# A change to a kernel

A Trainium2 kernel in Tile. Each change is traced through the code before it is run; then its result is given, and at the end why.

## The inputs

From the reference program:

~~~python
D_MODEL = 1024
BATCH = 1
SEQ = 256
DEPTH = 2
GRID_W = 64
CTX_LEN = 256
HEAD_DIM = 64
N_HEADS_A = 8
N_KV_A = 2
N_HEADS_B = 8
N_KV_B = 2
G_A = N_HEADS_A // N_KV_A
G_B = N_HEADS_B // N_KV_B
QA = N_HEADS_A * HEAD_DIM
KVA = N_KV_A * HEAD_DIM
QB = N_HEADS_B * HEAD_DIM
KVB = N_KV_B * HEAD_DIM
IN_PROJ_WIDTH = QA + 2 * KVA + QB + 2 * KVB
IN_SPLITS = (QA, QA + KVA, QA + 2 * KVA, QA + 2 * KVA + QB, QA + 2 * KVA + QB + KVB)
MIX_OUT_WIDTH = QA + QB
WINDOW = 128
Q_BLOCK = 128
ROPE_THETA = 10000.0
ATTN_SCALE = HEAD_DIM ** -0.5
CONV_WIDTH = 3
D_FF = 2816
N_EXPERTS = 8
TOP_K = 2
D_FF_EXPERT = 3584
N_ADA = 6
EPS = 1e-6
N_ATTN_LAYERS = (DEPTH + 1) // 2
N_CONV_LAYERS = DEPTH // 2
kernel_name = 'hybrid_dit_gqa_window_shortconv_moe'
_drawn_inputs = setup_inputs
def setup_inputs(seed: int = 0) -> dict:
    key = jax.random.key(seed)
    ks = jax.random.split(key, 25)
    f32 = jnp.float32
    D = D_MODEL
    NE, NO = N_ATTN_LAYERS, N_CONV_LAYERS
    def nrm(k, shape, scale):
        return jax.random.normal(k, shape, f32) * scale
    return {
        'x': nrm(ks[0], (BATCH, SEQ, D), 1.0),
        'c': nrm(ks[1], (BATCH, D), 1.0),
        'ctx': nrm(ks[2], (BATCH, CTX_LEN, D), 1.0),
        'c_ctx': nrm(ks[3], (D,), 1.0),
        'ada_w': nrm(ks[4], (DEPTH, D, N_ADA * D), 0.5 * D ** -0.5),
        'ada_b': nrm(ks[5], (DEPTH, N_ADA * D), 0.01),
        'norm1_g': 1.0 + nrm(ks[6], (DEPTH, D), 0.05),
        'norm2_g': 1.0 + nrm(ks[7], (DEPTH, D), 0.05),
        'attn_w_in': nrm(ks[8], (NE, D, IN_PROJ_WIDTH), D ** -0.5),
        'attn_w_out': nrm(ks[9], (NE, MIX_OUT_WIDTH, D), MIX_OUT_WIDTH ** -0.5),
        'qnorm_a': 1.0 + nrm(ks[10], (NE, HEAD_DIM), 0.05),
        'knorm_a': 1.0 + nrm(ks[11], (NE, HEAD_DIM), 0.05),
        'qnorm_b': 1.0 + nrm(ks[12], (NE, HEAD_DIM), 0.05),
        'knorm_b': 1.0 + nrm(ks[13], (NE, HEAD_DIM), 0.05),
        'sink_b': nrm(ks[14], (NE, N_HEADS_B), 0.5),
        'ffn_w_gate': nrm(ks[15], (NE, D, D_FF), D ** -0.5),
        'ffn_w_up': nrm(ks[16], (NE, D, D_FF), D ** -0.5),
        'ffn_w_down': nrm(ks[17], (NE, D_FF, D), D_FF ** -0.5),
        'conv_w_in': nrm(ks[18], (NO, D, 3 * D), D ** -0.5),
        'conv_w': nrm(ks[19], (NO, CONV_WIDTH, D), CONV_WIDTH ** -0.5),
        'conv_w_out': nrm(ks[20], (NO, D, D), D ** -0.5),
        'router_w': nrm(ks[21], (NO, D, N_EXPERTS), D ** -0.5),
        'moe_w_gate': nrm(ks[22], (NO, N_EXPERTS, D, D_FF_EXPERT), D ** -0.5),
        'moe_w_up': nrm(ks[23], (NO, N_EXPERTS, D, D_FF_EXPERT), D ** -0.5),
        'moe_w_down': nrm(ks[24], (NO, N_EXPERTS, D_FF_EXPERT, D), D_FF_EXPERT ** -0.5),
    }
def setup_inputs(seed=0):
    import zlib
    import numpy as np
    out = dict(_drawn_inputs(seed))
    spreads = {}
    factors = {'qnorm_a': 8.0, 'knorm_a': 8.0, 'qnorm_b': 8.0, 'knorm_b': 8.0, 'sink_b': 8.0}
    for name, (base, spread) in spreads.items():
        noise = np.random.default_rng([zlib.crc32(name.encode()), seed]).standard_normal(out[name].shape)
        drawn = base * np.exp(spread * noise) if base else spread * noise
        out[name] = jnp.asarray(drawn.astype(out[name].dtype))
    for name, factor in factors.items():
        out[name] = (out[name] * factor).astype(out[name].dtype)
    return out
~~~

## The kernel

This version passes the check below. Parts that the changes do not touch are left out, as marked.

~~~python
from contextlib import ExitStack
import numpy as np
import concourse.bass as bass
import concourse.tile as tile
from concourse import mybir
F32 = mybir.dt.float32
F32R = mybir.dt.float32r
I32 = mybir.dt.int32
AF = mybir.ActivationFunctionType
OP = mybir.AluOpType
AX = mybir.AxisListType
D = 1024
KD = D // 128
S = 256
NT = S // 128
NE = 8
FC = 512
NFC = 3584 // FC
NG = 2816 // 256
EPS = 1e-6
NEG = -1e30
V_C, V_CC, V_N1, V_N2, V_AB, V_CW, V_R = 0, 1, (2, 4), (3, 5), (6, 12), 18, 21
C_TRI, C_M0, C_M1, C_IO, C_COS, C_SIN, C_NSIN, C_LT8, C_END = (0, 128, 256, 384, 512, 576, 640, 704, 768)
def trunk(ctx, tc, i, out, dbg=None):
# ... lines 25 to 27 left out
    def pool(name, bufs, space=None, side="left"):
        kw = {"space": space} if space else {"side": side}
        return tc.tile_pool(name=name, bufs=bufs, reuse_waits="tile", **kw)
    PS = bass.MemoryType.PSUM
    const = ctx.enter_context(pool("const", 1))
    small = ctx.enter_context(pool("small", 2))
    raw1 = ctx.enter_context(pool("raw1", 5))
    cur = {}
    def acc():
        return cur["acc"].tile([128, 512], F32, name="acc")
    def pm():
        return cur["pm"].tile([128, 512], F32, name="pm")
    def dump(name, ap):
        if name in dbg:
            sp.dma_start(dbg[name], ap)
    raws = [(raw1, 5)]
    turn = [0]
    def load(src, n=2048):
        order = [p for p, b in raws for _ in range(b)]
        p = order[turn[0] % len(order)]
        turn[0] += 1
        t = p.tile([128, 2048], F32, name="raw")
        sp.dma_start(t[:, :n], src)
        return t
    def parts(r, p):
        hi = p.tile([128, 1024], F32R, name="hi")
        lo = p.tile([128, 1024], F32R, name="lo")
        act.activation(hi, r, AF.Copy)
        dve.tensor_sub(lo, r, hi.bitcast(F32))
        return hi, lo
# ... lines 58 to 70 left out
    LEAD = 7
    FIRST = 4 + 3 * NG + 16
    extra = {}
    ready, at, used = {}, [0, None], [0]
    def feed(upto):
        while at[0] <= min(upto, 2 * len(order) - 1):
            u, h = divmod(at[0], 2)
            if h == 0:
                if u in extra:
                    at[1] = extra.pop(u)()
                    sp.dma_start(at[1], order[u])
                else:
                    at[1] = load(order[u])
            ready[at[0]] = parts(at[1][:, h * 1024:(h + 1) * 1024], cur["early"] if at[0] < 4 else cur["split"])
            at[0] += 1
    def take(lead=LEAD):
        feed(used[0] + lead)
        used[0] += 1
        return ready.pop(used[0] - 1)
    vec = const.tile([128, 29, 8], F32, name="vec")
    cid = const.tile([128, 130], F32, name="cid")
    cst = const.tile([128, C_END], F32, name="cst")
    x = const.tile([128, NT, D], F32, name="x")
    ident, sel = cid[:, 0:128], cid[:, 128:130]
    iota = cst[:, C_IO:C_IO + 128]
    epsd = const.tile([128, 1], F32, name="epsd")
    eps64 = const.tile([128, 1], F32, name="eps64")
    one = const.tile([128, 1], F32, name="one")
    spad = const.tile([128, KD, 32], F32, name="spad")
    ada = [const.tile([128, 6, KD, 2], F32, name=f"ada{l}") for l in range(2)]
    amod = {(l, n): const.tile([128, KD, 2], F32, name=f"amod{l}{n}") for l in range(2) for n in range(2)}
    def modulate(l, n, ks=slice(0, KD)):
        w = ks.stop - ks.start
        g = vec[:, (V_N1 if n == 0 else V_N2)[l], ks]
        r = 1 if l else 2
        dve.scalar_tensor_tensor(amod[l, n][:, ks, 0:r], ada[l][:, 3 * n + 1, ks, 0:r], 1.0,
                                 g[:, :, None].to_broadcast([128, w, r]), op0=OP.add, op1=OP.mult)
    pending = [(8 + 4 * (w - 2) + j, 0, w, j) for w in range(2, 6) for j in range(4)]
    pending += [(24 + 4 * w + j, 1, w, j) for w in range(6) for j in range(4)]
    def ada_sum(raw, ps):
        raw = raw.rearrange("p (k c) -> p k c", k=KD)
        for h in range(2):
            for q in range(4):
                kk = h * 4 + q
                pe.matmul(ps[q * 32:(q + 1) * 32, 0:256], spad[:, kk, :], raw[:, kk, :],
                          start=(h == 0), stop=(h == 1), tile_position=(0, q * 32))
    def ada_copy(ps):
        sb = small.tile([128, 256], F32, name="adasb")
        act.copy(sb, ps[:, 0:256])
        return sb
    def ada_turn(ps, sb):
        for m in range(2):
            pe.matmul(ps[:, 2 * m:2 * m + 2], sb[:, m * 128:(m + 1) * 128], sel, start=True, stop=True)
    def ada_add(ps, l, ws, k0):
        if len(ws) == 2:
            dst, bias = ada[l][:, ws[0]:ws[1] + 1, k0, :], vec[:, V_AB[l] + ws[0]:V_AB[l] + ws[1] + 1, k0]
        else:
            dst, bias = ada[l][:, ws[0], k0:k0 + 2, :], vec[:, V_AB[l] + ws[0], k0:k0 + 2]
        dve.tensor_add(dst, ps[:, 0:4].rearrange("p (m r) -> p m r", m=2), bias[:, :, None].to_broadcast([128, 2, 2]))
    class Unit:
        def __init__(self, n=0):
            self.idx, self.l, self.w, self.j = pending.pop(n)
            self.raw = load(i["ada_w"][self.idx])
        def sum(self, ps):
            self.ps = ps
            ada_sum(self.raw, ps)
        def copy(self):
            self.sb = ada_copy(self.ps)
        def turn(self):
            ada_turn(self.ps, self.sb)
        def finish(self):
            self.turn()
            self.add()
        def add(self):
            ada_add(self.ps, self.l, (self.w,), 2 * self.j)
            if self.j == 3 and self.w in (1, 4):
                modulate(self.l, (self.w - 1) // 3)
    quick = {}
    def ada_vector():
        idx, l, w, j = pending.pop(0)
        raw = load(i["ada_w"][idx]).rearrange("p (k c) -> p k c", k=KD)
        if j == 0:
            quick["a"] = ph.tile([128, 4, 256], F32, name="adav", bufs=1)
        a = quick["a"][:, j]
        dve.tensor_scalar(a, raw[:, 0], spad[:, 0, 0:1], None, op0=OP.mult)
        for k in range(1, KD):
            dve.scalar_tensor_tensor(a, raw[:, k], spad[:, k, 0:1], a, op0=OP.mult, op1=OP.add)
        quick["n"] = (l, w, j + 1)
    def ada_vector_turn():
        l, w, n = quick["n"]
        ps = pm()
        for m in range(2 * n):
            c = slice((m % 2) * 128, (m % 2) * 128 + 128)
            pe.matmul(ps[:, m:m + 1], quick["a"][:, m // 2, c], one, start=True, stop=True)
        dve.tensor_add(ada[l][:, w, 0:2 * n, 0], ps[:, 0:2 * n], vec[:, V_AB[l] + w, 0:2 * n])
        if w in (1, 4):
            modulate(l, (w - 1) // 3)
    def gate_rows(l, w, hs=(0, 1), g=None):
        g = g or cur["gate"].tile([128, D], F32, name="g")
        for h in hs:
            ps = pm()
            for k in range(4):
                pe.transpose(ps[:, k * 128:(k + 1) * 128],
                             ada[l][:, w, 4 * h + k, 0:1].to_broadcast([128, 128]), ident)
            act.copy(g[:, h * 512:(h + 1) * 512], ps)
        return g
    def root(st, ss):
        if ss.shape[1] == 2:
            dve.tensor_add(ss[:, 0:1], ss[:, 0:1], ss[:, 1:2])
        act.activation(st, ss[:, 0:1], AF.Sqrt, bias=epsd, scale=1.0 / D)
        dve.reciprocal(st, st)
    def halves(w):
        return [[p[:, 512 * h:512 * h + 512] for h in range(2)] for p in w]
    def mac(ps, hh, hl, wh, wl, first, last):
        for j, p in enumerate(ps):
            pe.matmul(p, hh, wh[j], start=first, stop=False)
        for j, p in enumerate(ps):
            pe.matmul(p, hh, wl[j], start=False, stop=False)
        for j, p in enumerate(ps):
            pe.matmul(p, hl, wh[j], start=False, stop=last)
# ... lines 191 to 195 left out
    xT = pX.enter_context(pool("xt", 1)).tile([128, KD, 512], F32, name="xT")
    vv = att.tile([128, 4, 256], F32, name="vv")
    rows = att.tile([128, 264], F32, name="rows")
    T1 = att.tile([128, NT, 4, 2, 32], F32, name="T1")
    T2 = att.tile([128, NT, 4, 2, 32], F32, name="T2")
    rq = att.tile([128, NT, 16], F32, name="rq")
    nsk = att.tile([128, 8], F32, name="nsk")
# ... lines 203 to 206 left out
    pa2 = pA2.enter_context(pool("pa2", 2))
    cur["acc"] = pP.enter_context(pool("accA", 6, PS))
    cur["pm"] = pP.enter_context(pool("pmA", 2, PS))
    hh = pa.tile([128, KD, S], F32R, name="hh")
    hl = pa.tile([128, KD, S], F32R, name="hl")
    qh_ = pa.tile([128, KD, 1024], F32R, name="qh_")
    ql_ = pa.tile([128, KD, 1024], F32R, name="ql_")
    class Row:
        pass
    def fetch(s, t):
        if s:
            r = pa2.tile([128, D], F32, name="xh")
            sp.dma_start(r, i["ctx"][t * 128:(t + 1) * 128, :])
            return r
        sp.dma_start(x[:, t], i["x"][t * 128:(t + 1) * 128, :])
        return x[:, t]
    def normed(src, s):
        dst = src if s else pa2.tile([128, D], F32, name="xh")
        ss = small.tile([128, 2], F32, name="ss")
        for h in range(2):
            c = slice(512 * h, 512 * h + 512)
            act.activation(xT[:, 2 * h:2 * h + 2, 256:512], src[:, c].rearrange("p (a b) -> p a b", a=2), AF.Square,
                           accum_out=ss[:, h:h + 1])
        st = small.tile([128, 1], F32, name="st")
        root(st, ss)
        dve.tensor_scalar(dst, src, st, None, op0=OP.mult)
        return dst
    def turned_rows(xh, s, t, g, ps):
        for k in range(4):
            kk = 4 * g + k
            pe.transpose(ps[:, k * 128:(k + 1) * 128], xh[:, kk * 128:(kk + 1) * 128], ident)
        dst = xT[:, 4 * g:4 * g + 4, s * 256 + t * 128:s * 256 + t * 128 + 128]
        (act.copy if t else dve.tensor_copy)(dst, ps.rearrange("p (k c) -> p k c", k=4))
    def modulated(k, s):
        c = slice(s * 256, (s + 1) * 256)
        full = pa2.tile([128, 256], F32, name="full")
        if s:
            dh, dl = (pa2.tile([128, 256], F32R, name=n, bufs=4) for n in ("ch", "cl"))
        else:
            dh, dl = hh[:, k], hl[:, k]
        a, b = amod[0, 0][:, k, s:s + 1], ada[0][:, 0, k, s:s + 1]
        act.activation(dh, xT[:, k, c], AF.Identity, scale=a, bias=b)
        dve.tensor_scalar(full, xT[:, k, c], a, b, op0=OP.mult, op1=OP.add)
        dve.tensor_sub(dl, full, dh.bitcast(F32))
        return dh, dl
    def w_in_parts(k, raw):
        kvh, kvl = (pa2.tile([128, 512], F32R, name=n, bufs=4) for n in ("kvh", "kvl"))
        act.activation(kvh, raw[:, 1024:1536], AF.Copy)
        act.activation(qh_[:, k], raw[:, 0:1024], AF.Copy)
        dve.tensor_sub(kvl, raw[:, 1024:1536], kvh.bitcast(F32))
        dve.tensor_sub(ql_[:, k], raw[:, 0:1024], qh_[:, k].bitcast(F32))
        return kvh, kvl
# ... lines 259 to 270 left out
    warm = small.tile([128, 1], F32, name="warm", bufs=1)
    act.activation(warm, epsd, AF.Sqrt)
    kvacc = [acc() for _ in range(2)]
    q0 = [acc() for _ in range(2)]
    kvacc += [acc() for _ in range(2)]
    hc, kv = {}, {}
    class Shift:
        def __init__(self, k, ps):
            self.k, self.ps = k, ps
            ada_sum(ada_raw[k], self.ps)
            self.sb = ada_copy(self.ps)
        def finish(self):
            ada_turn(self.ps, self.sb)
            ada_add(self.ps, 0, (0, 1), self.k)
            modulate(0, 0, slice(self.k, self.k + 1))
            modulated(self.k, 0)
    def keys(k, t):
        if t < 2:
            c = slice(t * 128, (t + 1) * 128)
            a, b = hh[:, k, c], hl[:, k, c]
        else:
            c = slice((t - 2) * 128, (t - 1) * 128)
            a, b = (p[:, c] for p in hc[k])
        mac([kvacc[t]], a, b, [kv[k][0]], [kv[k][1]], k == 0, k == KD - 1)
    def queries(ps, k, t, g=slice(0, 2)):
        c = slice(t * 128, (t + 1) * 128)
        w = [h[g] for h in halves((qh_[:, k], ql_[:, k]))]
        mac(ps, hh[:, k, c], hl[:, k, c], *w, k == 0, k == KD - 1)
    xh = [normed(src[0, t], 0) for t in range(NT)]
    step = Shift(0, kvacc[2])
    for g in range(2):
        for t in range(NT):
            turned_rows(xh[t], 0, t, g, pm())
        if g == 0:
            step.finish()
    kv[0] = w_in_parts(0, in_raw[0])
    step = Shift(1, kvacc[3])
    LAG = 2
    for k in range(KD):
# ... lines 310 to 319 left out
        if k == 0:
            src.update({(1, t): fetch(1, t) for t in range(NT)})
            step.finish()
        keys(k, 0)
        if k == KD - 1:
# ... lines 325 to 336 left out
        if k + 2 < KD:
            step.finish()
        if k >= LAG:
            keys(k - LAG, 3)
# ... lines 341 to 356 left out
    def rope(dst, src, t, g, n, tmp):
        t1 = T1[:, t, g].rearrange("p g e c -> p g (e c)")
        dve.tensor_mul(dst, src, t1[:, :, None, :].to_broadcast([128, *n, 64]))
        for e in range(2):
            dve.tensor_mul(tmp[:, :, :, e * 32:(e + 1) * 32], src[:, :, :, (1 - e) * 32:(2 - e) * 32],
                           T2[:, t, g, e][:, :, None, :].to_broadcast([128, *n, 32]))
        dve.tensor_add(dst, dst, tmp)
    pB = ExitStack()
    pb = pB.enter_context(pool("pb", 1))
    sqs = [hk.tile([128, 1024], F32, name="sq")] * 2
    qf = {(0, 1): xT[:, 4], (1, 0): xT[:, 6], (1, 1): xT[:, 7]}
    kTh = pb.tile([128, 4, 512], F32R, name="kTh")
    kTl = pb.tile([128, 4, 512], F32R, name="kTl")
    qT = {0: pb.tile([128, 16, 128], F32R, name="qT0")}
    class Keys:
        def __init__(self, s):
            self.s = s
            self.psum = kvacc[2 * s:2 * s + 2]
            self.sq = hk.tile([128, 2, 4, 64], F32, name="kj", bufs=2)
            for m in range(2):
                act.activation(self.sq[:, m].rearrange("p h c -> p (h c)"), self.psum[m][:, 0:256], AF.Square)
        def sums(self):
            self.ss = hk.tile([128, 8], F32, name="kss", bufs=2)
            dve.reduce_sum(self.ss, self.sq.rearrange("p m h c -> p (m h) c"), axis=AX.X)
            act.activation(self.ss, self.ss, AF.Sqrt, bias=epsd, scale=1.0 / 64)
        def values(self):
            for m in range(2):
                act.copy(vv[:, 2 - 2 * self.s + m], self.psum[m][:, 256:512])
        def heads(self):
            dve.reciprocal(self.ss, self.ss)
            kn = hk.tile([128, 2, 4, 64], F32, name="kn")
            tmp = hk.tile([128, 4, 64], F32, name="kt")
# ... lines 389 to 403 left out
        def turn(self, m, banks):
            kc = 2 - 2 * self.s + m
            for e, dst in enumerate((kTh, kTl)):
                for h in range(4):
                    pe.transpose(banks[e][:, h * 128:(h + 1) * 128],
                                 self.ks[:, e, 4 * m + h].rearrange("p d c -> p (d c)"), ident)
                (dve.tensor_copy if e else act.copy)(dst[:, :, kc * 128:(kc + 1) * 128],
                                                     banks[e].rearrange("p (k c) -> p k c", k=4))
    def query_squares(srcs, t, g0=0):
        for g, src in enumerate(srcs, g0):
            act.activation(sqs[t][:, 512 * g:512 * g + 512], src, AF.Square)
    def query_sums(t, g):
        dve.reduce_sum(rq[:, t, 8 * g:8 * g + 8], sqs[t][:, 512 * g:512 * g + 512].rearrange("p (h c) -> p h c", c=64),
                       axis=AX.X)
    def query_root(t):
        act.activation(rq[:, t], rq[:, t], AF.Sqrt, bias=eps64, scale=1.0)
        dve.reciprocal(rq[:, t], rq[:, t])
    class Heads:
        def __init__(self, src, t, g):
            self.t, self.g = t, g
            self.src = src.rearrange("p (h c) -> p h c", c=64)
            self.qr = pb.tile([128, 8, 64], F32, name="qr")
            self.tmp = pb.tile([128, 8, 64], F32, name="qj")
            self.qs = pb.tile([128, 8, 2, 64], F32R, name="qs")
        def half(self, e):
            dve.tensor_mul(self.tmp[:, :, e * 32:(e + 1) * 32], self.src[:, :, (1 - e) * 32:(2 - e) * 32],
                           T2[:, self.t, self.g, e][:, None, :].to_broadcast([128, 8, 32]))
        def begin(self):
            t1 = T1[:, self.t, self.g].rearrange("p e c -> p (e c)")
            dve.tensor_mul(self.qr, self.src, t1[:, None, :].to_broadcast([128, 8, 64]))
            self.half(0)
        def add(self):
            self.half(1)
            dve.tensor_add(self.qr, self.qr, self.tmp)
        def high(self):
            act.copy(self.qs[:, :, 0], self.qr)
        def low(self):
            dve.tensor_sub(self.qs[:, :, 1], self.qr, self.qs[:, :, 0].bitcast(F32))
        def turn(self, a, ps):
            for j in range(4):
                pe.transpose(ps[:, j * 128:(j + 1) * 128],
                             self.qs[:, 4 * a + j].rearrange("p e c -> p (e c)").bitcast(F32), ident)
        def store(self, a, ps, copy):
            copy(qT[self.t][:, 8 * self.g + 4 * a:8 * self.g + 4 * a + 4], ps.rearrange("p (k c) -> p k c", k=4))
# ... lines 448 to 493 left out
    oTh, oTl = (ot.tile([128, KD, S], F32R, name=n) for n in ("oTh", "oTl"))
    cur["early"] = pD.enter_context(pool("early", 4, side="right"))
    pb2 = pC.enter_context(pool("pb2", 4, side="right"))
    qT[1] = pB.enter_context(pool("pb3", 1)).tile([128, 16, 128], F32R, name="qT1")
    cur["acc"] = ctx.enter_context(pool("acc", 4, PS))
    ptp = pP.enter_context(pool("pt", 2, PS))
    oop = pP.enter_context(pool("oo", 1, PS))
    cur["pm"] = pP.enter_context(pool("ad", 1, PS))
    mask = pb2.tile([128, NT, 128], F32R, name="mask", bufs=1)
    idr = pb2.tile([128, 128], F32R, name="idr", bufs=1)
    class Pair:
        oacc = {}
        def __init__(self, t, j):
            self.t, self.j, self.kv = t, j, j // 2
        def scores(self):
            self.banks = [acc() for _ in range(2)]
            t = self.t
            for e, ps in enumerate(self.banks):
                q = qT[t][:, 2 * self.j + e]
                pe.matmul(ps, q, kTh[:, self.kv, :], start=True, stop=False)
                if self.j >= 4:
                    mk = slice(384, 512) if t == 0 else slice(256, 384)
                    pe.matmul(ps[:, mk], idr, mask[:, t], start=False, stop=False)
                pe.matmul(ps, q, kTl[:, self.kv, :], start=False, stop=True)
        def most(self):
            t, j = self.t, self.j
            self.mx = pb2.tile([128, 2], F32, name="mx")
            for e, ps in enumerate(self.banks):
                dve.reduce_max(self.mx[:, e:e + 1], ps, axis=AX.X)
            dve.scalar_tensor_tensor(self.mx, self.mx, -1.0, rq[:, t, 2 * j:2 * j + 2], op0=OP.mult, op1=OP.mult)
            if j >= 4:
                sk = nsk[:, 2 * j - 8:2 * j - 6]
                dve.tensor_tensor(self.mx, self.mx, sk, op=OP.min)
                self.ex = pb2.tile([128, 2], F32, name="ex")
                dve.tensor_sub(self.ex, self.mx, sk)
        def weights(self):
            t, j = self.t, self.j
            self.den = pb2.tile([128, 2], F32, name="den")
            self.p = []
            if j >= 4:
                act.activation(self.ex, self.ex, AF.Exp)
            for e in range(2):
                p = pb2.tile([128, 512], F32, name="p", bufs=6)
                act.activation(p, self.banks[e], AF.Exp, bias=self.mx[:, e:e + 1],
                               scale=rq[:, t, 2 * j + e:2 * j + e + 1], accum_out=self.den[:, e:e + 1])
                self.p.append(p)
        def normalise(self):
            if self.j >= 4:
                dve.tensor_add(self.den, self.den, self.ex)
            dve.reciprocal(self.den, self.den)
            for e in range(2):
                dve.tensor_scalar(self.p[e], self.p[e], self.den[:, e:e + 1], None, op0=OP.mult)
        def turn(self):
            self.tp = [ptp.tile([128, 512], F32, name="pt") for _ in range(2)]
            for e in range(2):
                for kc in range(4):
                    pe.transpose(self.tp[e][:, kc * 128:(kc + 1) * 128], self.p[e][:, kc * 128:(kc + 1) * 128], ident)
        def turned(self):
            self.pts = [pb2.tile([128, 512], F32, name="pt") for _ in range(2)]
            for e in range(2):
                act.copy(self.pts[e], self.tp[e])
        def values(self):
            t, j = self.t, self.j
            if j % 4 == 0:
                Pair.oacc[t, j // 4] = oop.tile([128, 512], F32, name="oo")
            ob = Pair.oacc[t, j // 4]
            c = slice((j % 4) * 128, (j % 4) * 128 + 128)
            for kc in range(4):
                for e in range(2):
                    pe.matmul(ob[64 * e:64 * e + 64, c], vv[:, kc, self.kv * 64:self.kv * 64 + 64],
                              self.pts[e][:, kc * 128:(kc + 1) * 128], start=(kc == 0), stop=(kc == 3),
                              tile_position=(0, 64 * e))
        def finish(self):
            if self.j % 4 == 3:
                t, j = self.t, self.j
                ks, c = slice(j - 3, j + 1), slice(t * 128, (t + 1) * 128)
                v = Pair.oacc[t, j // 4].rearrange("p (k c) -> p k c", k=4)
                act.copy(oTh[:, ks, c], v)
                dve.tensor_sub(oTl[:, ks, c], v, oTh[:, ks, c].bitcast(F32))
    def out_step(t, ws, ks):
        c = slice(t * 128, (t + 1) * 128)
        for k in ks:
            mac(mix[t], oTh[:, k, c], oTl[:, k, c], *halves(ws[k]), k == 0, k == KD - 1)
    pairs = [Pair(t, j) for t in range(NT) for j in range(8)]
    NP = len(pairs)
    later = {0: (0, 1), 4: (1, 0), 8: (1, 1)}
    stored, units = [], []
    done = []
    for n in range(NP + 3):
        unit = Unit() if n < NP else None
        units.append(unit)
        new = n // 4 * 4 if n // 4 * 4 in later else None
        for f in stored:
            f()
        stored = []
        if n >= 4:
            pairs[n - 4].finish()
        for u in done:
            u.add()
# ... lines 593 to 606 left out
        if unit:
            unit.sum(pm() if n > 1 else ptp.tile([128, 512], F32, name="pt"))
# ... lines 609 to 624 left out
        if new is not None and n >= new + 2:
            a = n - new - 2
            ps = ptp.tile([128, 512], F32, name="pt")
            more.turn(a, ps)
            stored.append(lambda a=a, ps=ps, h=more: h.store(a, ps, act.copy))
        if unit and n:
            done = units[n - 1:] if n == 1 else [unit]
            for u in done:
                u.turn()
        if NP - 4 <= n < NP:
            feed(n - NP + 4)
        if n == NP:
# ... lines 637 to 640 left out
            feed(7)
            mix = [[acc() for _ in range(2)] for _ in range(NT)]
            w_out = [take(0) for _ in range(KD)]
            out_step(0, w_out, range(4))
            g1 = gate_rows(0, 2, (0,))
        if n == NP + 1:
            feed(9)
            out_step(0, w_out, range(4, KD))
            gate_rows(0, 2, (1,), g1)
    pairs[-1].finish()
    pC.close()
    pP.close()
# ... lines 653 to 656 left out
    def add_rows(accs, g, t, h, ss):
        c = slice(512 * h, 512 * h + 512)
        tmp = mt.tile([128, 512], F32, name="rtmp")
        dve.tensor_mul(tmp, accs[t][h], g[:, c])
        dve.tensor_add(x[:, t, c], x[:, t, c], tmp)
        act.activation(tmp, x[:, t, c], AF.Square, accum_out=ss[:, h:h + 1])
    def first_rows(accs, g):
        ss = small.tile([128, 2], F32, name="ss")
        for h in range(2):
            add_rows(accs, g, 0, h, ss)
        return ss
    class Boundary:
        def __init__(self, accs, g, l, n, skip=0):
            self.accs, self.g, self.l, self.n = accs, g, l, n
            self.xs = mp.tile([128, NT, D], F32, name="xhat")
            self.units = [Unit(skip) for _ in range(4)]
        def scale(self, t, st):
            dve.tensor_scalar(self.xs[:, t, 0:512], x[:, t, 0:512], st, None, op0=OP.mult)
            act.activation(self.xs[:, t, 512:1024], x[:, t, 512:1024], AF.Copy, scale=st)
        def flip(self, t, g):
            for k in range(2):
                kk = 2 * g + k
                pe.transpose(self.turn[g][:, k, t * 128:(t + 1) * 128], self.xs[:, t, kk * 128:(kk + 1) * 128], ident)
        def hidden(self, kk, th, tl):
            ps = self.turn[kk // 2][:, kk % 2]
            a, b = amod[self.l, self.n][:, kk, 0:1], ada[self.l][:, 3 * self.n, kk, 0:1]
            full = mt.tile([128, S], F32, name="full")
            act.activation(th[:, kk], ps, AF.Identity, scale=a, bias=b)
            if kk % 2:
                act.activation(full, ps, AF.Identity, scale=a, bias=b)
            else:
                dve.tensor_scalar(full, ps, a, b, op0=OP.mult, op1=OP.add)
            dve.tensor_sub(tl[:, kk], full, th[:, kk].bitcast(F32))
        def middle(self, ss0):
            u = self.units
            ss1 = small.tile([128, 2], F32, name="ss")
            st0, st1 = (small.tile([128, 1], F32, name="st") for _ in range(2))
            root(st0, ss0)
            self.scale(0, st0)
            add_rows(self.accs, self.g, 1, 0, ss1)
            u[0].sum(acc())
            u[0].copy()
            add_rows(self.accs, self.g, 1, 1, ss1)
            u[1].sum(acc())
            u[1].copy()
            self.turn = [pm().rearrange("p (k c) -> p k c", k=2) for _ in range(4)]
            for g in range(4):
                self.flip(0, g)
            u[0].turn()
            u[2].sum(acc())
            u[1].turn()
            root(st1, ss1)
            self.scale(1, st1)
            u[0].add()
            u[1].add()
            u[2].copy()
        def next(self):
            th = ph.tile([128, KD, S], F32R, name="th", bufs=1)
            tl = ph.tile([128, KD, S], F32R, name="tl", bufs=1)
            for g in range(4):
                self.flip(1, g)
                self.hidden(2 * g, th, tl)
                self.hidden(2 * g + 1, th, tl)
                if g == 0:
                    self.units[2].turn()
                    self.units[2].add()
            ws = [take(LEAD - n) for n in range(4)]
            ps = [acc()[:, 0:S] for _ in range(4)]
            for k in range(KD):
                c = slice(k * 128, (k + 1) * 128)
                for p, (hi, lo) in zip(ps, ws):
                    pe.matmul(p, hi[:, c], th[:, k], start=(k == 0), stop=False)
                    pe.matmul(p, lo[:, c], th[:, k], start=False, stop=False)
                    pe.matmul(p, hi[:, c], tl[:, k], start=False, stop=(k == KD - 1))
            self.units[3].sum(pm())
            self.units[3].copy()
            return th, tl, ps[0:2], ps[2:4]
    def dense(ps, th, tl):
        for s in range(2):
            hi, lo = take()
            d = ps[:, s * S:(s + 1) * S]
            for k in range(KD):
                c = slice(k * 128, (k + 1) * 128)
                pe.matmul(d, hi[:, c], th[:, k], start=(k == 0), stop=False)
                pe.matmul(d, hi[:, c], tl[:, k], start=False, stop=False)
                pe.matmul(d, lo[:, c], th[:, k], start=False, stop=(k == KD - 1))
    def two(v):
        hi = ph.tile([128, 512], F32R, name="yh")
        lo = ph.tile([128, 512], F32R, name="yl")
        act.copy(hi, v)
        dve.tensor_sub(lo, v, hi.bitcast(F32))
        return hi, lo
    def project(accs, y, first):
        for s in range(2):
            w = halves(take())
            for t in range(NT):
                c = slice(s * S + t * 128, s * S + (t + 1) * 128)
                mac(accs[t], y[0][:, c], y[1][:, c], *w, first and s == 0, False)
    def project_rows(accs, ws, y, t):
        for s in range(2):
            c = slice(s * S + t * 128, s * S + (t + 1) * 128)
            mac(accs[t], y[0][:, c], y[1][:, c], *halves(ws[s]), False, s == 1)
    step = Boundary(mix, g1, 0, 1)
    ss = first_rows(mix, g1)
    feed(11)
    out_step(1, w_out, range(KD))
    step.middle(ss)
    pD.close()
    actx.close()
    ph = mctx.enter_context(pool("ph", 2))
    th, tl, *first = step.next()
    dump("x1", x)
    raw2 = ctx.enter_context(pool("raw2", 3, side="right"))
    raws.append((raw2, 3))
    ffn = [[acc() for _ in range(2)] for _ in range(NT)]
    prev = None
    def columns(v):
        return [(slice(n * S, (n + 1) * S), p) for n, p in enumerate(v)] if type(v) is list else [(slice(0, 2 * S), v)]
    for g in range(NG):
        if g:
            first = pm(), pm()
            for p in first:
                dense(p, th, tl)
        if g == 1:
            step.units[3].finish()
        if g in (4, 8):
            ada_vector_turn()
        if g == 1:
            gate = gate_rows(0, 5)
        sg = ph.tile([128, 512], F32, name="sg")
        hd = ph.tile([128, 512], F32, name="hd")
        for (c, pg), (_, pu) in zip(*map(columns, first)):
            act.activation(sg[:, c], pg, AF.Silu)
            dve.tensor_mul(hd[:, c], pu, sg[:, c])
        y = two(hd)
        if prev:
            project(ffn, prev, g == 1)
        prev = y
        ada_vector()
    act.activation(warm, epsd, AF.Sqrt)
    ws = [take(5), take(4)]
    step = Boundary(ffn, gate, 1, 0, 1)
    project_rows(ffn, ws, prev, 0)
    ss = first_rows(ffn, gate)
    project_rows(ffn, ws, prev, 1)
    step.middle(ss)
    th, tl, *first = step.next()
    dump("x2", x)
    extra[FIRST + 5] = lambda: mp.tile([128, NT, D], F32, name="xhat").rearrange("p t d -> p (t d)")
    m1 = ctx.enter_context(pool("m1", 1, side="right"))
    am, bm, rw = amod[1, 1], ada[1][:, 3], vec[:, V_R:V_R + 8, :]
    rp = m1.tile([128, KD, NE], F32, name="rp")
    br = m1.tile([128, NE], F32, name="br")
    lg = m1.tile([128, NT, NE], F32, name="lg")
    over = m1.tile([128, 1], I32, name="over")
    tri = m1.tile([128, 128], F32R, name="tri")
    ones = m1.tile([128, 128], F32R, name="ones")
    dve.tensor_copy(tri, cst[:, C_TRI:C_TRI + 128])
    dve.tensor_scalar(ones, cst[:, C_TRI:C_TRI + 128], 0.0, 1.0, op0=OP.mult, op1=OP.add)
    zp = [ph.tile([128, 2, S + 2], F32, name=f"zp{n}", bufs=1) for n in range(2)]
    for z in zp:
        dve.memset(z[:, :, 0:1], 0.0)
        dve.memset(z[:, :, S + 1:S + 2], 0.0)
    mix = [[acc() for _ in range(2)] for _ in range(NT)]
    prev = None
    for j in range(4):
        b = list(first) if j == 0 else [pm(), pm()]
        if j:
            for p in b:
                dense(p, th, tl)
        pcc, pu = b
        cs = ph.tile([128, 2, S], F32, name="sg")
        z = zp[j % 2]
        for m, ((_, p), (_, u)) in enumerate(zip(columns(pcc), columns(pu))):
            n = m + 1 if j == 0 else 2
            d = cs[:, m:n]
            act.copy(d, p.rearrange("p (k c) -> p k c", c=S))
            dve.tensor_mul(z[:, m:n, 1:S + 1], u.rearrange("p (k c) -> p k c", c=S), d)
        cv = ph.tile([128, 2, S], F32, name="hd")
        for m in range(2):
            k = 2 * j + m
            dve.tensor_scalar(cv[:, m], z[:, m, 0:S], vec[:, V_CW, k:k + 1], None, op0=OP.mult)
            for w in (1, 2):
                dve.scalar_tensor_tensor(cv[:, m], z[:, m, w:w + S], vec[:, V_CW + w, k:k + 1], cv[:, m],
                                         op0=OP.mult, op1=OP.add)
        pb_ = pm()
        dense(pb_, th, tl)
        if j in (1, 3):
            ada_vector_turn()
        if j == 1:
            gate = gate_rows(1, 2)
        dve.tensor_mul(cv, pb_.rearrange("p (k c) -> p k c", k=2), cv)
        y = two(cv.rearrange("p k c -> p (k c)"))
        if prev:
            project(mix, prev, j == 1)
        prev = y
        if j == 0:
            step.units[3].finish()
            ada_vector()
        if j in (1, 2):
            ada_vector()
        if j == 2:
            dve.tensor_mul(rp, rw, am[:, :, 0:1].to_broadcast([128, KD, NE]))
            ps = pm()
            for k in range(KD):
                pe.matmul(ps[:, 0:NE], bm[:, k, 0:1].to_broadcast([128, 128]), rw[:, k], start=(k == 0),
                          stop=(k == KD - 1))
            dve.tensor_copy(br, ps[:, 0:NE])
            units = [Unit() for _ in range(2)]
    ws = [take(6), take(5)]
    rs = const.tile([128, NT], F32, name="rs")
    flat = [pm().rearrange("p (k c) -> p k c", k=2) for _ in range(4)]
    hT = ph.tile([128, KD, S], F32, name="th", bufs=1)
    sl = m1.tile([128, NT, NE], F32R, name="sl")
    pos = m1.tile([128, NT, NE], F32, name="pos")
    lt8 = cst[:, C_LT8:C_LT8 + 64].rearrange("p (a b) -> p a b", a=8)
    def flip_rows(t, g, copy):
        c = slice(t * 128, (t + 1) * 128)
        for k in range(2):
            kk = 2 * g + k
            pe.transpose(flat[g][:, k, c], x[:, t, kk * 128:(kk + 1) * 128], ident)
        copy(hT[:, 2 * g:2 * g + 2, c], flat[g][:, :, c])
    def logits(t, ks):
        for k in ks:
            pe.matmul(pl[:, t * 8:t * 8 + 8], hT[:, k, t * 128:(t + 1) * 128], rp[:, k], start=(k == 0),
                      stop=(k == KD - 1))
    def choose(t):
        dve.scalar_tensor_tensor(lg[:, t], pl[:, t * 8:t * 8 + 8], rs[:, t:t + 1], br, op0=OP.mult, op1=OP.add)
        gt = m1.tile([128, 8, 8], F32, name="gt")
        eq = m1.tile([128, 8, 8], F32, name="eq")
        rank = m1.tile([128, NE], F32, name="rank")
        lj = lg[:, t, None, :].to_broadcast([128, 8, 8])
        li = lg[:, t, :, None].to_broadcast([128, 8, 8])
        dve.tensor_tensor(eq, lj, li, op=OP.is_equal)
        dve.tensor_tensor(gt, lj, li, op=OP.is_gt)
        dve.tensor_mul(eq, eq, lt8)
        dve.tensor_add(gt, gt, eq)
        dve.reduce_sum(rank, gt, axis=AX.X)
        dve.tensor_scalar(sl[:, t], rank, 1.5, None, op0=OP.is_lt)
    project_rows(mix, ws, prev, 0)
    ss = first_rows(mix, gate)
    project_rows(mix, ws, prev, 1)
    pl = acc()
    root(rs[:, 0:1], ss)
    for g in range(4):
        flip_rows(0, g, act.copy)
    ss = small.tile([128, 2], F32, name="ss")
    add_rows(mix, gate, 1, 0, ss)
    logits(0, range(KD))
    add_rows(mix, gate, 1, 1, ss)
    for g in range(2):
        flip_rows(1, g, act.copy)
    units[0].sum(acc())
    choose(0)
    for g in range(2, 4):
        flip_rows(1, g, dve.tensor_copy if g % 2 else act.copy)
    logits(1, range(KD))
    root(rs[:, 1:2], ss)
    units[1].sum(acc())
    choose(1)
    for u in units:
        u.copy()
    slf = sl.rearrange("p t e -> p (t e)")
    pp = acc()
    pe.matmul(pp[:, 0:16], tri, slf, start=True, stop=False)
    pe.matmul(pp[:, 8:16], ones, sl[:, 0], start=False, stop=True)
    dve.scalar_tensor_tensor(pos.rearrange("p t e -> p (t e)"), pp[:, 0:16], 1.0, slf.bitcast(F32), op0=OP.add,
                             op1=OP.mult)
    mctx.close()
    me = ctx.enter_context(pool("me", 2))
    late = ExitStack()
    lp = late.enter_context(pool("late", 1))
    for n in range(2):
        extra[FIRST + 10 + n] = lambda n=n: lp.tile([128, 2048], F32, name=f"late{n}")
    gts = m1.tile([128, NT, NE], F32, name="gts")
    def gates():
        mx = m1.tile([128, NT], F32, name="mx")
        sm = m1.tile([128, NT], F32, name="sm")
        n = pm()
        pe.matmul(n[:, 0:8], ones, sl[:, 0], start=True, stop=False)
        pe.matmul(n[:, 0:8], ones, sl[:, 1], start=False, stop=True)
        dve.reduce_max(mx, lg, axis=AX.X)
        dve.tensor_sub(gts, lg, mx[:, :, None].to_broadcast([128, NT, NE]))
        act.activation(gts, gts, AF.Exp)
        dve.tensor_mul(gts, gts, sl.bitcast(F32))
        dve.reduce_sum(sm, gts, axis=AX.X)
        dve.reciprocal(sm, sm)
        dve.tensor_mul(gts, gts, sm[:, :, None].to_broadcast([128, NT, NE]))
        most = m1.tile([128, 1], F32, name="most")
        dve.reduce_max(most, n[:, 0:8], axis=AX.X)
        dve.tensor_scalar(over, most, 128.5, None, op0=OP.is_gt)
        for u in units:
            u.finish()
        dump("lg", lg)
        dump("gts", gts)
        dump("pos", pos)
    class Expert:
        pass
    def choice(E, e, scaled):
        name, n = ("os", 1) if scaled else ("oh", 2)
        c = me.tile([128, NT, 128], F32, name=name, bufs=n)
        for t in range(NT):
            if scaled:
                dve.tensor_scalar(c[:, t], iota, pos[:, t, e:e + 1], rs[:, t:t + 1], op0=OP.is_equal, op1=OP.mult)
            else:
                dve.tensor_scalar(c[:, t], iota, pos[:, t, e:e + 1], None, op0=OP.is_equal)
        setattr(E, name, c)
    def gather(E, e, ks):
        if ks[0] == 0:
            E.eh = me.tile([128, KD, 128], F32R, name="eh")
            E.el = me.tile([128, KD, 128], F32R, name="el")
        E.ps = pm()
        for k, kk in enumerate(ks):
            for t in range(NT):
                pe.matmul(E.ps[:, k * 128:(k + 1) * 128], x[:, t, kk * 128:(kk + 1) * 128], E.os[:, t],
                          start=(t == 0), stop=(t == NT - 1))
    def gathered(E, e, ks, quick=False):
        h = me.tile([128, 512], F32, name="y", bufs=1)[:, 0:128 * len(ks)].rearrange("p (k c) -> p k c", c=128)
        for k, kk in enumerate(ks):
            ps, a, b = E.ps[:, k * 128:(k + 1) * 128], am[:, kk, 0:1], bm[:, kk, 0:1]
            act.activation(E.eh[:, kk] if quick else h[:, k], ps, AF.Identity, scale=a, bias=b)
            if quick:
                dve.tensor_scalar(h[:, k], ps, a, b, op0=OP.mult, op1=OP.add)
        ks = slice(ks[0], ks[-1] + 1)
        if not quick:
            act.copy(E.eh[:, ks], h)
        dve.tensor_sub(E.el[:, ks], h, E.eh[:, ks].bitcast(F32))
        if ks.stop == KD:
            choice(E, e, False)
    def slots(E, e):
        E.ps = pm()
        for t in range(NT):
            pe.transpose(E.ps[:, t * 128:(t + 1) * 128], E.oh[:, t], ident)
        for t in range(NT):
            pe.matmul(E.ps[:, S:S + 1], E.oh[:, t], gts[:, t, e:e + 1], start=(t == 0), stop=(t == NT - 1))
    def slotted(E):
        E.ohT = me.tile([128, S], F32R, name="ohT", bufs=3)
        E.gs = me.tile([128, 1], F32, name="gs")
        act.copy(E.ohT, E.ps[:, 0:S])
        act.copy(E.gs, E.ps[:, S:S + 1])
    def flip(C):
        C.ps = pm()
        for k in range(4):
            pe.transpose(C.ps[:, k * 128:(k + 1) * 128], C.hd[:, k * 128:(k + 1) * 128], ident)
    def turned(C):
        C.dh = me.tile([128, 512], F32R, name="dh", bufs=1)
        C.dl = me.tile([128, 512], F32R, name="dl", bufs=1)
        act.copy(C.dh, C.ps)
        dve.tensor_sub(C.dl, C.ps, C.dh.bitcast(F32))
    def hidden_part(C):
        sg = me.tile([128, 512], F32, name="sg", bufs=1)
        act.activation(sg, C.g, AF.Silu)
        C.hd = me.tile([128, 512], F32, name="hd", bufs=1)
        dve.tensor_mul(C.hd, C.u, sg)
    def output(E, q):
        if "y" not in cur:
            late.close()
            cur["y"] = ctx.enter_context(pool("ys", 4))
        y = me.tile([128, 512], F32, name="y", bufs=1)
        yh = cur["y"].tile([128, 512], F32R, name="yh")
        yl = cur["y"].tile([128, 512], F32R, name="yl")
        dve.scalar_tensor_tensor(y, E.accs[q], E.gs, g2[:, 512 * q:512 * q + 512], op0=OP.mult, op1=OP.mult)
        act.copy(yh, y)
        dve.tensor_sub(yl, y, yh.bitcast(F32))
        E.ys[q] = (yh, yl)
    def scatter(pair, q, t):
        ps = pair[-1].ps = pm()
        for n, E in enumerate(pair):
            for m, y in enumerate(E.ys[q]):
                pe.matmul(ps, E.ohT[:, t * 128:(t + 1) * 128], y, start=(n + m == 0),
                          stop=(n + 1 == len(pair) and m == 1))
    def scattered(pair, q, t):
        c = slice(512 * q, 512 * q + 512)
        if "macc" not in cur:
            cur["macc"] = mp.tile([128, NT, D], F32, name="xhat")
        macc = cur["macc"]
        dve.tensor_add(macc[:, t, c], (x if pair[0] is experts[0] else macc)[:, t, c], pair[-1].ps)
    hooks = {}
    def hook(n, p, f, *a):
        hooks.setdefault((n, p), []).append((f, a))
    def run(n, p):
        for f, a in hooks.pop((n, p), []):
            f(*a)
    experts = [Expert() for _ in range(NE)]
    for e, E in enumerate(experts):
        E.ys = [None, None]
        n = e * NFC
        if e:
            hook(n - 4, 10, choice, E, e, True)
            for g in range(2):
                ks = range(4 * g, 4 * g + 4)
                hook(n - 3 + g, 2, gather, E, e, ks)
                hook(n - 3 + g, 4, gathered, E, e, ks)
            hook(n - 1, 2, slots, E, e)
            hook(n - 1, 3, slotted, E)
        if e + 1 < NE:
            for q in range(2):
                hook(n + NFC + 1 + q, 0, output, E, q)
            if e % 2:
                pair = experts[e - 1:e + 1]
                for m in range(4):
                    hook(n + NFC + 2 + m, 6, scatter, pair, m // 2, m % 2)
                    hook(n + NFC + 2 + m, 8, scattered, pair, m // 2, m % 2)
    choice(experts[0], 0, True)
    for g in range(4):
        ks = range(2 * g, 2 * g + 2)
        gather(experts[0], 0, ks)
        gathered(experts[0], 0, ks, True)
    g2 = cur["gate"].tile([128, D], F32, name="g")
    hook(1, 1, gates)
    hook(3, 2, gate_rows, 1, 5, (0, 1), g2)
    hook(2, 2, slots, experts[0], 0)
    hook(2, 3, slotted, experts[0])
    last, final = None, len(chunks) - 1
    for n in range(len(chunks)):
        e, c = chunks[n]
        E = experts[e]
        if c == 0:
            E.accs = [acc(), acc()]
        C = Expert()
        C.g, C.u = pm(), pm()
        for p in range(8):
            run(n, p)
            if last and p == 3:
                flip(last)
            if last and p == 4:
                turned(last)
            half, m, j = p // 4, (p // 2) % 2, p % 2
            hi, lo = take(LEAD if n < final else 3)
            for k in range(2):
                f = slice(k * 512, (k + 1) * 512)
                kk = 4 * half + 2 * j + k
                mac([C.u if m else C.g], E.eh[:, kk], E.el[:, kk], [hi[:, f]], [lo[:, f]],
                    kk == 0, kk == KD - 1)
        for p in range(8, 12):
            run(n, p)
            if p == (8 if n == 0 else 9):
                hidden_part(C)
            if last:
                s = p - 8
                w = take(LEAD if n < final else 2)
                k = slice(s * 128, (s + 1) * 128)
                r = last.c * 4 + s
                mac(last.E.accs, last.dh[:, k], last.dl[:, k], *halves(w), r == 0, r == 4 * NFC - 1)
        C.E, C.c = E, c
        last = C
    flip(last)
    turned(last)
    ends = {(q, t): pm() for q in range(2) for t in range(NT)}
    def end(E, q, t, first):
        for m, y in enumerate(E.ys[q]):
            pe.matmul(ends[q, t], E.ohT[:, t * 128:(t + 1) * 128], y, start=first and m == 0, stop=not first and m == 1)
    macc = cur["macc"]
    for q, t in ends:
        end(experts[-2], q, t, True)
    w = [halves(take(3)) for _ in range(4)]
    for q in range(2):
        for s in range(4):
            k = slice(s * 128, (s + 1) * 128)
            mac(E.accs[q:q + 1], last.dh[:, k], last.dl[:, k], w[s][0][q:q + 1], w[s][1][q:q + 1], False, s == 3)
    output(E, 0)
    for t in range(NT):
        end(E, 0, t, False)
    y = me.tile([128, 512], F32, name="sg", bufs=1)
    dve.scalar_tensor_tensor(y, E.accs[1], E.gs, g2[:, 512:1024], op0=OP.mult, op1=OP.mult)
    for t in range(NT):
        pe.matmul(ends[1, t], E.ohT[:, t * 128:(t + 1) * 128].bitcast(F32), y, start=False, stop=True)
    for q, t in ends:
        c = slice(512 * q, 512 * q + 512)
        dve.tensor_add(macc[:, t, c], macc[:, t, c], ends[q, t])
        sp.dma_start(out[t * 128:(t + 1) * 128, c], macc[:, t, c])
    manual.close()
    flag = nc.values_load(over[0:1, 0:1], min_val=0, max_val=1)
    with tc.If(flag > 0):
        spill(tc, i, out, load, pm, acc, me, m1, x, macc, rs, am, bm, pos, gts, g2, iota, ident)
def spill(tc, i, out, load, pm, acc, me, m1, x, macc, rs, am, bm, pos, gts, g2, iota, ident):
    nc = tc.nc
    pe, act, dve, sp = nc.tensor, nc.scalar, nc.vector, nc.sync
    p2 = m1.tile([128, NT, NE], F32, name="p2")
    dve.tensor_scalar(p2, pos, 128.0, None, op0=OP.subtract)
    for e in range(NE):
        oh = me.tile([128, NT, 128], F32, name="oh")
        os = me.tile([128, NT, 128], F32, name="os", bufs=1)
        for t in range(NT):
            dve.tensor_scalar(oh[:, t], iota, p2[:, t, e:e + 1], None, op0=OP.is_equal)
            dve.tensor_scalar(os[:, t], oh[:, t], rs[:, t:t + 1], None, op0=OP.mult)
        h = me.tile([128, KD, 128], F32, name="eh")
        for g in range(2):
            ps = pm()
            for k in range(4):
                kk = 4 * g + k
                for t in range(NT):
                    pe.matmul(ps[:, k * 128:(k + 1) * 128], x[:, t, kk * 128:(kk + 1) * 128], os[:, t],
                              start=(t == 0), stop=(t == NT - 1))
            for k in range(4):
                kk = 4 * g + k
                dve.tensor_scalar(h[:, kk], ps[:, k * 128:(k + 1) * 128], am[:, kk, 0:1], bm[:, kk, 0:1],
                                  op0=OP.mult, op1=OP.add)
        accs = [acc(), acc()]
        for c in range(NFC):
            pg, pu = pm(), pm()
# ... lines 1158 to 1163 left out
            sg = me.tile([128, 512], F32, name="sg", bufs=1)
            act.activation(sg, pg, AF.Silu)
            hd = me.tile([128, 512], F32, name="hd", bufs=1)
# ... lines 1167 to 1170 left out
            dT = me.tile([128, 512], F32, name="y", bufs=1)
# ... lines 1172 to 1180 left out
        ohT = me.tile([128, 512], F32, name="sg", bufs=1)
# ... lines 1182 to 1185 left out
        for q in range(2):
            c = slice(512 * q, 512 * q + 512)
            y = me.tile([128, 512], F32, name="y", bufs=1)
# ... lines 1189 to 1218 left out
def layout(x, c, ctx, c_ctx, ada_w, ada_b, norm1_g, norm2_g, attn_w_in, attn_w_out, qnorm_a, knorm_a, qnorm_b,
           knorm_b, sink_b, ffn_w_gate, ffn_w_up, ffn_w_down, conv_w_in, conv_w, conv_w_out, router_w, moe_w_gate,
           moe_w_up, moe_w_down):
    A = np.ascontiguousarray
    def col(v):
        return np.asarray(v).reshape(-1, KD, 128).transpose(2, 0, 1)
# ... lines 1225 to 1235 left out
    aw = np.asarray(ada_w).reshape(2, KD, 128, 6, D)
    units = [np.concatenate([aw[0, :, :, w, k * 128:(k + 1) * 128] for w in range(2)], axis=2) for k in range(KD)]
    for l in range(2):
        for w in range(2 if l == 0 else 0, 6):
            units += [aw[l, :, :, w, j * 256:(j + 1) * 256] for j in range(4)]
    a["ada_w"] = A(np.stack(units).transpose(0, 2, 1, 3)).reshape(48, 128, 2048)
    heads = lambda o, n: (o + 64 * np.arange(n)[:, None] + de[None, :]).reshape(-1)
    order = np.concatenate([heads(0, 8), heads(768, 8), heads(512, 2), heads(1280, 2),
# ... lines 1244 to 1257 left out
def kernel(**inputs):
    import concourse.bacc as bacc
    from concourse.bass_utils import run_bass_kernel_spmd
    arrays = {f"in_{n}_dram": a for n, a in layout(**inputs).items()}
    nc = bacc.Bacc("TRN2", target_bir_lowering=False, num_devices=1)
    ins = {n[3:-5]: nc.dram_tensor(n, a.shape, mybir.dt.from_np(a.dtype), kind="ExternalInput").ap()
           for n, a in arrays.items()}
    out = nc.dram_tensor("out_0_dram", (S, D), F32, kind="ExternalOutput").ap()
    with tile.TileContext(nc) as tc, ExitStack() as ctx:
        trunk(ctx, tc, ins, out)
    r = run_bass_kernel_spmd(nc, [arrays], core_ids=[0])
    return r.results[0]["out_0_dram"].reshape(1, S, D)
~~~

## The check

Each version is built for the chip and then run in the instruction-level simulator with its race detector on. The run must end, and the outputs must be finite and agree with the reference within bounds. A version can fail by a data race, a semaphore race, a deadlock, NaN or inf, wrong values, a read of memory that it has not written, or a refusal by the build. The simulator fills memory that was never written with NaN and refuses most reads of bytes that still belong to an earlier tile. Tile gives a tile its slot at its first write; tiles of one tag take their slots in the order in which the code first writes them, while other ready work may be reordered; a deadlock over slots is found when the kernel is built.

## Change 1, to the kernel above

~~~diff
--- before.py
+++ after.py
@@ -893,8 +893,10 @@
         dve.tensor_add(gt, gt, eq)
         dve.reduce_sum(rank, gt, axis=AX.X)
         dve.tensor_scalar(sl[:, t], rank, 1.5, None, op0=OP.is_lt)
+    units[0].sum(pm())
     project_rows(mix, ws, prev, 0)
     ss = first_rows(mix, gate)
+    units[0].copy()
     project_rows(mix, ws, prev, 1)
     pl = acc()
     root(rs[:, 0:1], ss)
@@ -906,7 +908,6 @@
     add_rows(mix, gate, 1, 1, ss)
     for g in range(2):
         flip_rows(1, g, act.copy)
-    units[0].sum(acc())
     choose(0)
     for g in range(2, 4):
         flip_rows(1, g, dve.tensor_copy if g % 2 else act.copy)
@@ -914,8 +915,7 @@
     root(rs[:, 1:2], ss)
     units[1].sum(acc())
     choose(1)
-    for u in units:
-        u.copy()
+    units[1].copy()
     slf = sl.rearrange("p t e -> p (t e)")
     pp = acc()
     pe.matmul(pp[:, 0:16], tri, slf, start=True, stop=False)
~~~

### Trace

1. The hunks, in order.
 - Hunk 1 adds `units[0].sum(pm())` before `project_rows(mix, ws, prev, 0)`, so unit 0's sums go to a `pm` PSUM tile. It also adds `units[0].copy()` after `first_rows`, taking an `adasb` slot.
 - Hunk 2 removes `units[0].sum(acc())`, one `acc` tile fewer.
 - Hunk 3 replaces the copy loop with `units[1].copy()`.

2. Data of the moved sum. `ada_sum` reads `spad` and `self.raw`. The raw is loaded by `units = [Unit() for _ in range(2)]` at j == 2, before the new line. Each matmul writes `ps[q*32:(q+1)*32, 0:256]`, with start at h = 0 and stop at h = 1, one quadrant per q. These are column tiles, not row tiles, so they may share a bank. `acc` and `pm` tiles are both `[128, 512]` F32, one full bank. `copy` reads 0:256 on all four quadrants after they are written. Operands are legal as before.

3. The `adasb` tag, in `small` with 2 buffers. `step.units[3].finish()` at j == 0 ends the previous tile. Then units[0].sb and units[1].sb live until `u.finish()` in `gates`, still two. `ada_vector` uses none. Space is unchanged.

4. The `acc` tag, 4 buffers: mix holds 4; then `pl`, units[1] and `pp` follow, first written as mix banks end. Before there were four followers, now three. `experts[0].accs` are first written at n = 1, p = 8, after `gates` at n = 1, p = 1. Nothing tightens here.

5. The `pm` tag. Its size is in left-out lines, but `acc` takes 4 of 8 banks and `ends` keeps 4 `pm` tiles open at once, so it is 4. Unit 0's tile is not finished by `copy`: `turn` writes `ps[:, 2 * m:2 * m + 2]` and `add` reads it, both in `gates`. It therefore holds a bank throughout the router section. `flat` has four tiles, called earlier but first written later by `flip_rows(0, g)`. First-write order is unit 0, flat[0], flat[1], flat[2], flat[3]: five tiles for four banks.

6. Does flat[3] wait for ever? Unit 0 ends only after `gates`. `gates` has a matmul on `sl[:, 1]`, and `sl` comes from `choose`, which needs `logits`, which needs hT columns from flat[3]. Waiting on unit 0 would close a cycle. Another possible release is flat[0], whose last accessors are the transposes and copy of `flip_rows(1, 0, act.copy)`, written later in the code.

7. Does `flip_rows(1, 0)` need flat[3]? It reads `x[:, 1, 0:256]`, produced by `add_rows(mix, gate, 1, 0, ss)`, which reads `accs[1][0]`, finished by `project_rows(mix, ws, prev, 1)`. It writes the other half of flat[0], which already has its slot, after the t = 0 copy has read it. It writes hT columns 128:256. It needs neither `logits(0)`, `pl` nor flat[3]. It is ready work and no first write, so it may go ahead of the blocked transposes. Then flat[0] is released and flat[3] takes that bank from the free pool. The cost is a delay, provided the scheduler passes the blocked instruction and takes any free slot.

8. This reorder delays `logits(0)` at k = 6, 7. Could `logits(1)` at k = 0, with start, clear the bits of bank `pl` in between? The Trainium skill's PSUM page says such a clear covers the whole bank in the written quadrants, so k = 6 would overwrite. However, `choose(0)` reads `pl[:, t * 8:t * 8 + 8]` on VectorE before `logits(1)` in the code. Tile serialises VectorE and TensorE on one bank, so `logits(1)` follows `choose(0)`, which follows all of `logits(0)`. The groups cannot interleave.

9. Later `pm` users while unit 0 holds a bank. Expert 0's four `gather` tiles each end in `gathered`, and three banks suffice. At n = 0, C.g and C.u make three with unit 0, and end at `hidden_part`, p = 8. At n = 1, C.g and `n` of `gates` make three; `u.finish()` then frees unit 0 before C.u at p = 2. The count never passes four. The hook for `slots` comes at n = 2.

10. Before the new sum, the j = 3 `pm` tiles end in `act.copy(d, ...)`, the `z` products, `dve.tensor_mul(cv, ...)` and `ada_vector_turn`'s add, none waiting on flat or unit 0. The first slot is obtainable. Unit 0's raw is released earlier than before, which cannot block loads.

11. Weighing. The riskiest new access is flat[3]'s first write with unit 0 holding a bank; `flip_rows(1, g, act.copy)` closes it because its inputs are independent of flat[3] and frees flat[0]. A deadlock at build remains possible if slots rotate strictly. No fault in values or ordering is visible. The forecast is a pass, with that deadlock as the main alternative.

Verdict before the run: it passes the check (chance of passing: 64 in 100).

### Result

The version deadlocked.

~~~text
DeadlockException: Deadlock detected!
Tile raw_5630 (needed by I-5631, InstDMACopy from kernel.py::50) is waiting for a slot of tag 'raw' (without tag= or offset=, a tile's tag is its name) of pool 'raw1' (bufs=5); all of that tag's slots are held by raw_5052, raw_5499, raw_5515, raw_5559, raw_5581.
Tile pm_5290 (needed by I-5351, InstMatmult from kernel.py::877) is waiting for a slot of tag 'pm' (without tag= or offset=, a tile's tag is its name) of pool 'pm' (bufs=4); all of that tag's slots are held by pm_5287, pm_5288, pm_5289, pm_5294.
If the tiles on a line above must be live at the same time, raise bufs= for their tag or give some of them another tag.
  line 1266, in kernel: with tile.TileContext(nc) as tc, ExitStack() as ctx:
~~~

## Trying a fix

The `pm` line names `pm_5290`, needed by a matmul at line 877, the transpose in `flip_rows`; all 4 `pm` slots are held. By call order `pm_5287` to `pm_5289` are `flat[0]` to `flat[2]`, and `pm_5294` is unit 0's tile, first written before them by the added `units[0].sum(pm())`. Steps 5 and 6 count these five tiles and the cycle through `gates`; the exit of step 7, `flip_rows(1, 0, act.copy)` going ahead and freeing `flat[0]`, did not happen, since `flat[0]` is still held. The message does not show why. The `raw` line, `raw_5630`, is likely prefetch stalled behind it. A repair must end unit 0's tile before `flat[3]`, by work written earlier. Its `finish` needs only its sums, so it can leave `gates`; the new `pm` placement stays.

~~~diff
--- before.py
+++ after.py
@@ -899,4 +899,5 @@
     units[0].copy()
     project_rows(mix, ws, prev, 1)
+    units[0].finish()
     pl = acc()
     root(rs[:, 0:1], ss)
@@ -946,6 +947,5 @@
         dve.reduce_max(most, n[:, 0:8], axis=AX.X)
         dve.tensor_scalar(over, most, 128.5, None, op0=OP.is_gt)
-        for u in units:
-            u.finish()
+        units[1].finish()
         dump("lg", lg)
         dump("gts", gts)
~~~

Unit 0's copy, turn and add now precede every `flat` transpose in the code and read none of their results, so `flat[3]` can take its bank. The add writes columns 4 and 5 of `ada[1][:, 5]`, disjoint from `ada_vector_turn` and unit 1, and read only by the later `gate_rows(1, 5)`. `adasb` and `pm` pressure fall, and `acc` is unchanged. The remaining risk is a second slot cycle among the raw loads that the first one hid, which seems small. Chance of passing: 90 in 100.

The patched version passed the check.

The run confirms that ending unit 0's `pm` tile ahead of the `flat` transposes removes the deadlock; the patched version was not run on a chip. The patch cures the fault and keeps the earlier sum and its `pm` bank, giving up only the late finish in `gates`. "A repair must end unit 0's tile before `flat[3]`" is too strong: writing `flip_rows(1, 0, act.copy)`, with its inputs, before `flip_rows(0, 3, act.copy)` would free `flat[0]` instead, a place no run tested.

## Why change 1 failed

The rule that decides which tile lacks a slot is given with the check: a tile takes its slot at its first write; and inside `tc.manual_schedule()`, closed by `manual.close()`, each engine keeps the written order. A tag can therefore open one tile more than its buffers only after an earlier one has ended, and here that end was left to work written later. Before the change unit 0's sum sat in an `acc()` tile, so the four `flat` tiles exactly filled `pm`.

On a chip. The build stops while the instructions are being ordered, so no program exists and nothing reaches a chip.

The trace in hindsight. Step 5 reached the fault: five tiles for four banks. Step 6 was right that unit 0's release is written after the blocked transpose, but wrong to call it a cycle of data: `gates` is not one instruction, and unit 0's `turn` and `add` read nothing that comes from `sl`. Both exits therefore rested on reordering past the blocked write. Step 7 then talked the fault away. It held that `flip_rows(1, 0)` "may go ahead of the blocked transposes", with the proviso that "the scheduler passes the blocked instruction and takes any free slot". The rule only says that ready work may be reordered; it promises no such pass, and the proviso was never closed.

The printed order was enough for doubt: in code order all of `flip_rows(0, g)` stands before the `add_rows` calls for t = 1 and before `flip_rows(1, g)`, so a fifth live tile has no release ahead of it. The patched version puts unit 0's release there.

Step 11 named the deadlock but ranked it below a pass; its claim that `flip_rows(1, g, act.copy)` "closes it" is false for the same reason as step 7, since inside `tc.manual_schedule()` inputs independent of `flat[3]` do not make Tile issue that work first.

To carry over. When a change moves a long-lived tile into a tag inside `tc.manual_schedule()`, count the tiles of that tag that are live together in code order; if that exceeds `bufs`, treat a release that depends on reordering past the blocked write as a likely deadlock.
